# A change to a kernel

A Trainium2 kernel in Tile. Each change is traced through the code before it is run; then its result is given, and at the end why.

## The inputs

From the reference program:

~~~python
D_MODEL = 1024
BATCH = 1
SEQ = 512
DEPTH = 2
CHUNK = 64
HEAD_DIM = 64
ATT_HEADS = 6
ATT_WIDTH = ATT_HEADS * HEAD_DIM
ATT_LEFT_CHUNKS = 8
ATT_BAND = (ATT_LEFT_CHUNKS + 1) * CHUNK
REL_CLIP = 128
CONV_WIDTH = D_MODEL // 4
CONV_KERNEL = 31
RET_HEADS = 6
RET_WIDTH = RET_HEADS * HEAD_DIM
D_MIX = ATT_WIDTH + CONV_WIDTH + RET_WIDTH
D_IN = 3 * ATT_WIDTH + 2 * CONV_WIDTH + 4 * RET_WIDTH
SPLITS = (ATT_WIDTH, 2 * ATT_WIDTH, 3 * ATT_WIDTH,
          3 * ATT_WIDTH + 2 * CONV_WIDTH,
          3 * ATT_WIDTH + 2 * CONV_WIDTH + RET_WIDTH,
          3 * ATT_WIDTH + 2 * CONV_WIDTH + 2 * RET_WIDTH,
          3 * ATT_WIDTH + 2 * CONV_WIDTH + 3 * RET_WIDTH)
D_FF = 4 * D_MODEL
ROPE_BASE = 10000.0
EPS = 1e-6
NEG_INF = -1e30
MLA_HEADS = 6
MLA_NOPE = 64
MLA_ROPE = 32
MLA_V = 64
MLA_Q_LORA = 256
MLA_KV_LORA = 128
NSA_HEADS = 6
NSA_KV_HEADS = 2
NSA_GROUP = NSA_HEADS // NSA_KV_HEADS
NSA_BRANCHES = 3
CMP_LEN = 32
CMP_STRIDE = 16
CMP_HIDDEN = 128
def setup_inputs(seed=0):
    out = dict(first_inputs(seed))
    for name, value in second_inputs(seed + 1).items():
        if name != "x":
            out[name + "_2"] = value
    return out
def setup_inputs(seed=0):
    import zlib
    import numpy as np
    out = dict(_drawn_inputs(seed))
    spreads = {}
    factors = {'norm_mlp_pre': 2.995,
     'norm_mlp_post': 3.146,
     'conv_ln_g': 3.345,
     'conv_ln_b': 3.552,
     'ffn1_norm_2': 8.0,
     'mix_norm_2': 8.0,
     'mla_q_norm_2': 8.0,
     'mla_kv_norm_2': 8.0,
     'nsa_gate_bias_2': 8.0,
     'nsa_cmp_pos_k_2': 8.0,
     'nsa_cmp_w1_k_2': 3.269,
     'nsa_cmp_w2_k_2': 3.128,
     'nsa_cmp_pos_v_2': 14.96,
     'ffn2_norm_2': 8.0,
     'final_norm_2': 8.167}
    for name, (base, spread) in spreads.items():
        noise = np.random.default_rng([zlib.crc32(name.encode()), seed]).standard_normal(out[name].shape)
        drawn = base * np.exp(spread * noise) if base else spread * noise
        out[name] = __import__('jax').numpy.asarray(drawn.astype(out[name].dtype))
    for name, factor in factors.items():
        out[name] = (out[name] * factor).astype(out[name].dtype)
    return out
~~~

## The kernel

This version passes the check below. Parts that the changes do not touch are left out, as marked.

~~~python
from contextlib import ExitStack
import numpy as np
import concourse.bacc as bacc
import concourse.bass as bass
import concourse.tile as tile
from concourse import mybir
from concourse.bass_utils import run_bass_kernel_spmd
from concourse.masks import make_identity
F32 = mybir.dt.float32
F32R = mybir.dt.float32r
I32 = mybir.dt.int32
AF = mybir.ActivationFunctionType
ALU = mybir.AluOpType
AX = mybir.AxisListType
PSUM = bass.MemoryType.PSUM
T = 512
D = 1024
KD = D // 128
NEG = -1e30
EPS = 1e-6
HALVES = ((0, 256), (256, 512))
FULL = ((0, 512),)
FF1 = 32
PARTS1 = ((0, 10), (10, 20), (20, 27), (27, 32))
FF2 = 22
PARTS2 = ((0, 9), (9, 18), (18, 22))
WOUT1_A = (5, 6, 7, 0)
WOUT1_B = (3, 4, 1, 2)
WOUT2_A = (6, 7, 0, 1)
WOUT2_B = (2, 3, 4, 5)
RAW_BUFS = 3
W_BUFS = 4
AHEAD = 2
WARM = 9
SLOTS = 50
MIX1 = dict(b=6, v=8, c=2)
MIX2 = dict(b=6, v=4, w=4, c=2, x=1)
FFN = dict(a=26)
BANKS = dict(d=3, s=2, t=2, o=1)
LAGS = dict(rq=(1, 0, 2, 3), rk=(2, 1, 3, 2), conv=(0, 1, 0, 1), rg=(1, 2, 2, 1), ca=(0, 2, 1, 1), cg=(0, 2, 0, 2),
            aq=(0, 3, 3, 1), ret=(2, 2, 0, 3), att=(2, 1, 3, 1), ak=(1, 3, 2, 2), nq=(1, 1, 1, 2), kc=(3, 2, 1),
            ks=(1, 1), kw=(1, 0, 0, 1), st=(0, 0, 1, 1), cw1=(0, 1, 2, 1), cq=(0, 3), nsa=(1, 1, 2, 1),
            vc=(0, 0, 1, 2), cw2=(2, 2, 3), mla=(2, 0, 0, 3), uv=(0, 1, 2), misc=(2, 0, 2, 1), sbk=(3, 2, 2, 2),
            cmp=(3, 0, 2), nv=(0, 0, 2), ckv=(1, 2, 2), sbq=(2, 1, 2, 1))
ENG0 = dict(wlo="v")
ENG1 = dict(pt0="a", pt1="v", pt2="a", st0="a", st1="a", st2="v", mh="a", y="v", av="a", nm0="a", nm1="v", nm2="v",
# ... lines 47 to 49 left out
CONV_STEP = 2
HEAD1 = 4
HEAD2 = 2
HEAD_STEPS = 2
CHAIN = 2
FACTOR_LAG = 4
# ... lines 56 to 95 left out
class Plan:
    def __init__(self):
        self.chunks, self.pos, self.seq = [], {}, []
    def add(self, blocks):
        cur = None
        for key, width, src in blocks:
            if cur is None or cur[0] + width > 1024:
                cur = [0, []]
                self.chunks.append(cur)
            self.pos[key] = (len(self.chunks) - 1, cur[0], width)
            cur[1].append((cur[0], src))
            cur[0] += width
    def lin(self, name, l, kname, cols):
        self.add(((kname, l, k), len(cols), (name, l, np.arange(128 * k, 128 * k + 128), cols)) for k in range(KD))
class Blank:
    def __getattr__(self, name):
        return self
    def __call__(self, *args, **kwargs):
        return self
    __getitem__ = __enter__ = __call__
    def __exit__(self, *args):
        return False
PAIRS = [(p, h) for p in range(3) for h in range(2)]
JOBS = dict(
# ... lines 120 to 124 left out
def _order(kinds):
    todo = {k: iter(v) for k, v in JOBS.items()}
    return [(k,) + next(todo[k]) for k in kinds.split()]
# ... lines 128 to 135 left out
def _plan():
# ... lines 137 to 139 left out
    def down(key, name, l, part):
        p.add((key + (l, f, o), 128, (name, l, rr(f), rr(o))) for o in range(8) for f in range(*part))
# ... lines 142 to 177 left out
    blank = Blank()
    Prog(blank, blank, ExitStack(), blank, blank, p).run()
    return p
def _pack_weights(chunks, inputs):
    w = np.zeros((len(chunks), 128, 1024), np.float32)
    for i, (n, parts) in enumerate(chunks):
        for off, (name, l, rows, cols) in parts:
            m = inputs[name][l]
            ok = cols >= 0
            if ok.all() and (np.diff(cols) == 1).all() and (np.diff(rows) == 1).all():
                b = m[rows[0]:rows[-1] + 1, cols[0]:cols[-1] + 1]
                w[i, :, off:off + len(cols)] = b
            else:
                for j, c in enumerate(cols):
# ... lines 192 to 194 left out
VEC = {}
def _vec_cols():
    n = 0
    def put(key, cols):
        nonlocal n
        VEC[key] = (n, cols)
        n += cols
# ... lines 202 to 216 left out
NVEC = _vec_cols()
def _pack_vec(inp):
    v = np.zeros((128, NVEC), np.float32)
    def put(key, a):
        o, n = VEC[key]
        v[:, o:o + n] = a
# ... lines 223 to 239 left out
def _bias_master(rel_bias):
    p = np.arange(128)[:, None]
    c = np.arange(512)[None, :]
    idx = np.clip(p + 384 - c, -128, 128) + 128
    m = rel_bias[:, :, idx]
    m[:, :, np.broadcast_to((c >= 448) & (p < 64), idx.shape)] = NEG
    return np.ascontiguousarray(m.astype(np.float32, copy=False))
def _tables():
# ... lines 248 to 257 left out
    for h in range(6):
        lg = np.log1p(-(2.0 ** (-5.0 - h)))
        gq = np.exp((np.arange(T) - 256) * lg)[None]
        gk = np.exp((256 - np.arange(T)) * lg)[None] * 0.125
        r = slice(64 * (h % 2), 64 * (h % 2) + 64)
        ret[h // 2, 0, r] = c64 * gq
        ret[h // 2, 1, r] = s64 * gq
# ... lines 265 to 267 left out
    def rope(rot):
        h = rot // 2
        fr = (f(500000.0) ** (-np.arange(h, dtype=f) / f(h))).astype(f)
        a = (pos[None, :] * fr[:, None]).astype(f).astype(np.float64)
        return np.concatenate([np.cos(a)] * 2, 0), np.concatenate([-np.sin(a), np.sin(a)], 0)
# ... lines 273 to 288 left out
CONSTS = ("ident", "one1", "m256", "m64", "tri", "neg1", "identr", "smask", "vec", "cmpv")
class Normed:
    def __init__(self, prog):
        self.hi, self.lo = ([prog.R(n) for _ in range(KD)] for n in ("hh", "hl"))
        self.rb, self.rt = prog.S(s="rb"), prog.SM("rt")
class Prog:
    def __init__(self, nc, tc, es, A, out, plan):
        self.nc, self.tc, self.A, self.out, self.plan = nc, tc, A, out, plan
        P = lambda n, b, **k: es.enter_context(tc.tile_pool(name=n, bufs=b, **k))
# ... lines 298 to 301 left out
        self.slots = P("s", SLOTS)
# ... lines 303 to 306 left out
        self.turn = 0
        self.pending, self.after = iter(()), iter(())
        self.eng = ENG0
        self.cur, self.loaded, self.live = -1, 0, {}
        self.record = not plan.seq
        if not self.record:
            self.consts()
        else:
            self.__dict__.update(dict.fromkeys(CONSTS, nc))
            self.ones = dict.fromkeys((1024, 256, 128), nc)
    def phase(self, name, **bufs):
        es = ExitStack()
        self.pools = {t: es.enter_context(self.tc.tile_pool(name=self.nm(name + t), bufs=b)) for t, b in bufs.items()}
        return es
    def nm(self, s):
        self.n += 1
        return f"{s}_{self.n}"
    def S(self, dt=F32, s="t"):
        return self.slots.tile([128, 512], dt, tag="s", name=self.nm(s))
    def R(self, s="r"):
        return self.S(F32R, s)
    def AR(self, s="a"):
        return self.pools["a"].tile([128, 512], F32R, tag="a", name=self.nm(s))
    def big(self, dt=F32, s="big"):
        return self.pools["b"].tile([128, 1280], dt, tag="b", name=self.nm(s))
    def V(self, s="v"):
        return self.pools["v"].tile([128, 384], F32, tag="v", name=self.nm(s))
    def W(self, s="w"):
        return self.pools["w"].tile([128, 256], F32, tag="w", name=self.nm(s))
    def SM(self, s="sm"):
        return self.small.tile([128, 32], F32, tag="sm", name=self.nm(s))
    def bank(self, t, w):
        return self.ps[t].tile([128, w], F32, tag=t, name=self.nm("p" + t))
    def pd(self, w=512):
        return self.bank("d", w)
    def psc(self, w=512):
        return self.bank("s", w)
    def ptr(self, w=512):
        return self.bank("t", w)
    def po(self, w=512):
        return self.bank("o", w)
    def pf(self, w=512):
        turns = "".join(t * b for t, b in BANKS.items())
        self.turn = (self.turn + 1) % len(turns)
        return self.bank(turns[self.turn], w)
    def consts(self):
        nc, A = self.nc, self.A
        def c(nm, shape, dt=F32):
            return self.cst.tile(shape, dt, tag=nm, name=nm)
        self.ident = c("ident", [128, 128])
        make_identity(nc, self.ident)
        self.ones = {}
        for d in (1024, 256, 128):
            self.ones[d] = c(f"ones{d}", [128, 1])
            nc.vector.memset(self.ones[d], 1.0 / d)
        self.one1 = c("one1", [128, 1])
        nc.vector.memset(self.one1, 1.0)
        self.m256 = c("m256", [128, 128])
        nc.vector.memset(self.m256, 1.0 / 256)
        self.m64 = c("m64", [128, 128])
        nc.vector.memset(self.m64, 0.0)
        nc.vector.memset(self.m64[0:64, 0:64], 1.0 / 64)
        nc.vector.memset(self.m64[64:128, 64:128], 1.0 / 64)
        self.tri = c("tri", [128, 128], F32R)
        nc.gpsimd.memset(self.tri.bitcast(F32), -1.0)
        nc.gpsimd.affine_select(self.tri, self.tri, pattern=[[-1, 128]], compare_op=ALU.is_ge,
                                fill=0.0, base=0, channel_multiplier=1)
        self.neg1 = c("neg1", [128, 128], F32R)
        nc.gpsimd.memset(self.neg1.bitcast(F32), -1.0)
        self.identr = c("identr", [128, 128], F32R)
        nc.vector.tensor_copy(self.identr, self.ident)
        self.smask = c("smask", [128, 128], F32R)
        nc.gpsimd.memset(self.smask.bitcast(F32), NEG)
        nc.gpsimd.affine_select(self.smask, self.smask, pattern=[[-1, 128]], compare_op=ALU.is_ge,
                                fill=0.0, base=0, channel_multiplier=1)
        nc.scalar.activation(c("warm", [128, 1]), self.one1, AF.Copy)
        ps = self.po(128)
        for _ in range(WARM):
            nc.tensor.matmul(ps, self.m256, self.m256, start=True, stop=True)
        self.vec = c("vec", [128, NVEC])
        nc.sync.dma_start(self.vec, A["vec"])
        self.cmpv = c("cmpv", [128, 4])
    def late_consts(self):
        if not self.record:
            self.nc.sync.dma_start(self.cmpv, self.A["cmpv"])
    def v(self, key, l, j=0, n=1):
        o, _ = VEC[key, l]
        return self.vec[:, o + j:o + j + n]
    def chunk(self, c):
        nc, seq = self.nc, self.plan.seq
        recent = seq[max(0, self.cur + 1 - W_BUFS):self.cur + 1]
        if c not in recent:
            self.cur += 1
            if self.record:
                seq.append(c)
            assert seq[self.cur] == c
        self.fetch(self.cur + 1 + AHEAD)
        return self.live[c]
    def fetch(self, end):
        nc, seq = self.nc, self.plan.seq
        while self.loaded < min(end, len(seq)):
            i = seq[self.loaded]
            self.loaded += 1
            n = self.plan.chunks[i][0]
            raw = self.rawp.tile([128, 1024], F32, tag="raw", name=self.nm("raw"))
            nc.sync.dma_start(raw[:, :n], self.A["w"][i][:, :n])
            h = self.wp.tile([128, 1024], F32R, tag="wh", name=self.nm("wh"))
            lo = self.wp.tile([128, 1024], F32R, tag="wl", name=self.nm("wl"))
            nc.scalar.activation(h[:, :n], raw[:, :n], AF.Copy)
            eng = nc.gpsimd if self.eng["wlo"] == "g" else nc.vector
            eng.tensor_tensor(lo[:, :n], raw[:, :n], h[:, :n].bitcast(F32), op=ALU.subtract)
            self.live[i] = (h, lo, raw)
    def blk(self, key):
        c, o, w = self.plan.pos[key]
        h, lo, _ = self.chunk(c)
        return h[:, o:o + w], lo[:, o:o + w]
    def blk_raw(self, key):
        c, o, w = self.plan.pos[key]
        return self.chunk(c)[2][:, o:o + w]
    def dense(self, ps, keys, rh, rl, t0=0, t1=512, first=True, last=True):
        mm, n = self.nc.tensor.matmul, len(keys)
        for j, key in enumerate(keys):
            h, lo = self.blk(key)
            mm(ps, h, rh[j][:, t0:t1], start=first and j == 0, stop=False)
            mm(ps, h, rl[j][:, t0:t1], start=False, stop=False)
            mm(ps, lo, rh[j][:, t0:t1], start=False, stop=last and j == n - 1)
    def lin(self, name, l, hd, bank=None):
        ps = (bank or self.pd)()
        self.dense(ps, [(name, l, k) for k in range(KD)], hd.hi, hd.lo)
        return ps
    def lin_tok(self, name, l, hd, width, tt, banks, sink):
        mm = self.nc.tensor.matmul
        ps = {t: b(width) for t, b in zip(tt, banks)}
        for k in range(KD):
            wh, wl = self.blk((name, l, k))
            for t in tt:
                s = slice(128 * t, 128 * t + 128)
                mm(ps[t], hd.hi[k][:, s], wh, start=k == 0, stop=False)
                mm(ps[t], hd.lo[k][:, s], wh, start=False, stop=False)
                mm(ps[t], hd.hi[k][:, s], wl, start=False, stop=k == KD - 1)
            self.step()
        def end():
            for t in tt:
                sink(t, ps[t], hd.rt[:, t:t + 1])
        return end
    def scaled(self, ps, hd, s="sc"):
        t = self.S(s=s)
        self.nc.vector.tensor_tensor(t, ps, hd.rb, op=ALU.mult)
        return t
    def open_mix(self, tok, names, l, hd, sink, halves):
        name, width = tok
        ps, ends = [self.pd() for _ in names], []
        for t0, t1 in HALVES if halves else FULL:
            ends.append(self.lin_tok(name, l, hd, width, range(t0 // 128, t1 // 128),
                                     (self.psc, self.pd) if halves and t0 == 0 else (self.psc, self.ptr) * 2, sink))
            for p, nm in zip(ps, names):
                self.dense(p[:, t0:t1], [(nm, l, k) for k in range(KD)], hd.hi, hd.lo, t0, t1)
                self.step()
            self.drain()
# ... lines 466 to 468 left out
    def copy(self, kind, dst, src, scale=None):
        nc, e = self.nc, self.eng[kind]
        if e == "a":
            nc.scalar.activation(dst, src, AF.Identity, scale=1.0 if scale is None else scale)
        elif scale is None:
            (nc.vector if e == "v" else nc.gpsimd).tensor_copy(dst, src)
        else:
            (nc.vector if e == "v" else nc.gpsimd).tensor_scalar(dst, src, scale, None, op0=ALU.mult)
    def hi(self, dst, src, scale=1.0):
        self.nc.scalar.activation(dst, src, AF.Copy, scale=scale)
    def lo(self, dst, src, hi, scale=None):
        if scale is None:
            self.nc.vector.tensor_tensor(dst, src, hi.bitcast(F32), op=ALU.subtract)
        else:
            self.nc.vector.scalar_tensor_tensor(dst, src, scale, hi.bitcast(F32), op0=ALU.mult, op1=ALU.subtract)
    def split(self, src, scale=None, s="sp"):
        h, l = self.R(s + "h"), self.R(s + "l")
        self.hi(h, src, 1.0 if scale is None else scale)
        self.lo(l, src, h, scale)
        return h, l
    def movings(self, src, scale=None):
        out = []
        for half in range(2):
            a, b = slice(64 * half, 64 * half + 64), slice(64 - 64 * half, 128 - 64 * half)
            m, lo = self.R("mh"), self.R("ml")
            self.nc.gpsimd.memset(lo[b].bitcast(F32), 0.0)
            self.hi(m[a], src[a], 1.0 if scale is None else scale)
            self.copy("mh", m[b], src[a], scale)
            self.lo(lo[a], src[a], m[a], scale)
            out.append((m, lo))
        return out
    def qk(self, ps, st, mv, c, stop=True):
        m, lo = mv
        self.nc.tensor.matmul(ps, st, m[:, c], start=True, stop=False)
        self.nc.tensor.matmul(ps, st, lo[:, c], start=False, stop=stop)
    def still(self, src, half, scale=None):
        a, b = slice(64 * half, 64 * half + 64), slice(64 - 64 * half, 128 - 64 * half)
        s = self.R("st")
        self.hi(s[a], src[a], 1.0 if scale is None else scale)
        self.lo(s[b], src[a], s[a], scale)
        return s
    def rstd(self, pc, n):
        nc = self.nc
        v, y, a = (self.SM(x)[:, :n] for x in "vya")
        yi = y.bitcast(I32)
        nc.vector.tensor_scalar(v, pc, EPS, None, op0=ALU.add)
        nc.vector.tensor_scalar(yi, v.bitcast(I32), 1, None, op0=ALU.logical_shift_right)
        nc.vector.tensor_scalar(yi, yi, -1, 0x5F3759DF, op0=ALU.mult, op1=ALU.add)
        for _ in range(3):
            nc.vector.tensor_tensor(a, y, y, op=ALU.mult)
            nc.vector.scalar_tensor_tensor(a, a, -0.5, v, op0=ALU.mult, op1=ALU.mult)
            nc.vector.scalar_tensor_tensor(y, a, 1.5, y, op0=ALU.add, op1=ALU.mult)
        return y
    def bcast_rows(self, y, nt, g, bank=None):
        nc = self.nc
        bt = self.S(s="bt")
        nc.vector.tensor_copy(
            bt[:, :nt * 128].rearrange("p (n r) -> p n r", n=nt * g),
            y.rearrange("p (n o) -> p n o", o=1).to_broadcast([128, nt * g, 128 // g]))
        rb = (bank or self.ptr)(nt * 128)
        for t in range(nt):
            s = slice(128 * t, 128 * t + 128)
            nc.tensor.transpose(rb[:, s], bt[:, s], self.ident)
        return rb
    def mean_rstd(self, accs, d, t0=0, t1=512, bank=None):
        nc, nt = self.nc, (t1 - t0) // 128
        pc = (bank or self.ptr)(nt)
        for t in range(nt):
            for i, acc in enumerate(accs):
                nc.tensor.matmul(pc[:, t:t + 1], acc[:, t0 + 128 * t:t0 + 128 * t + 128], self.ones[d],
                                 start=i == 0, stop=i == len(accs) - 1)
        return self.rstd(pc, nt)
    def rms_bcast(self, accs, d, t0=0, t1=512, bank=None):
        return self.bcast_rows(self.mean_rstd(accs, d, t0, t1, bank), (t1 - t0) // 128, 1, bank)
    def add_sq(self, acc, x, first):
        nc = self.nc
        if first:
            nc.scalar.activation(acc, x, AF.Square)
            return
        t = self.S(s="sq")
        w = t[:, :acc.shape[-1]]
        nc.scalar.activation(w, x, AF.Square)
        nc.vector.tensor_tensor(acc, acc, w, op=ALU.add)
    def gained(self, x, g, hd, k, t0=0, t1=512):
        s, g = slice(t0, t1), g[:, k:k + 1]
        self.nc.scalar.activation(hd.hi[k][:, s], x[:, s], AF.Identity, scale=g)
        self.nc.vector.scalar_tensor_tensor(hd.lo[k][:, s], x[:, s], g, hd.hi[k][:, s].bitcast(F32),
                                            op0=ALU.mult, op1=ALU.subtract)
    def factor_parts(self, hd, accs, lag=0):
        for _ in range(lag):
            yield
        y = self.mean_rstd(accs, 1024, bank=self.po)
        self.nc.vector.tensor_copy(hd.rt[:, 0:4], y)
        yield
        yield
        self.nc.scalar.activation(hd.rb, self.bcast_rows(y, 4, 1, self.po), AF.Copy)
    def factor(self, hd, accs):
        for _ in self.factor_parts(hd, accs):
            pass
    def softmax(self, scores, master, gate=None, negated=True):
        nc = self.nc
        st = self.SM("st")
        P = self.big(s="P")
        P = [P[:, o:o + 128 * (qt + 1)] for qt, o in enumerate((0, 128, 384, 768))]
# ... lines 573 to 592 left out
        nc.vector.reciprocal(r, st[:, 4:8])
        if gate is not None:
            nc.vector.tensor_tensor(r, r, gate, op=ALU.mult)
        for qt in range(4):
            self.copy(f"nm{qt}", P[qt], P[qt], r[:, qt:qt + 1])
        return self.transpose_p(P)
    KOFF = (0, 512, 896, 1152)
    def key_parts(self, t):
        return [t[:, o:o + 512 - 128 * kt] for kt, o in enumerate(self.KOFF)]
    def transpose_p(self, P):
        nc = self.nc
        out = self.big(s="pt")
        for kts in ((0,), (1,), (2, 3)):
            pt, o = self.ptr(), 0
            for kt in kts:
                for qt in range(kt, 4):
                    nc.tensor.transpose(pt[:, o:o + 128], P[qt][:, 128 * kt:128 * kt + 128], self.ident)
                    o += 128
            a = self.KOFF[kts[0]]
            self.copy(f"pt{kts[0]}", out[:, a:a + o], pt[:, :o])
        return self.key_parts(out)
    def pipeline(self, jobs):
        going = []
        def advance():
            for entry in list(going):
                kind, job, stage, wait = entry
                if wait:
                    entry[3] -= 1
                elif next(job, self) is self:
                    going.remove(entry)
                else:
                    entry[2:] = stage + 1, (LAGS.get(kind, ()) + (0,) * 32)[stage + 1]
# ... lines 625 to 630 left out
    def pv(self, po, v, o, pts, start=True, stop=True):
        for kt in range(4):
            for i, pt in enumerate(pts):
                a = 64 * i
                self.nc.tensor.matmul(po[a:a + 64, 128 * kt:512], v[kt][:, o + a:o + a + 64], pt[kt],
                                      start=start and kt == 0, stop=stop and kt == 3, skip_group_check=True)
    def mix1(self, l, hd, halves):
        nc, A = self.nc, self.A
# ... lines 639 to 641 left out
        def v_sink(dst):
            def sink(t, ps, r):
                dst[t] = self.V("v")
                self.copy("av", dst[t], ps, r)
            return sink
        def rotated(nm, p):
# ... lines 648 to 650 left out
            for a, b in ((0, 32), (32, 0), (64, 96), (96, 64)):
                nc.sync.dma_start(sw[a:a + 32], raw[b:b + 32])
            nc.sync.dma_start(ct, A["ret"][p, j])
            nc.sync.dma_start(sn, A["ret"][p, j + 1])
            yield
            nc.vector.tensor_tensor(raw, raw, ct, op=ALU.mult)
# ... lines 657 to 663 left out
        def retention(p, half):
# ... lines 665 to 667 left out
            for kts in ((0,), (1,), (2, 3)):
                ps, o = self.psc(), 0
                for kt in kts:
                    n = 512 - 128 * kt
                    self.qk(ps[:, o:o + n], k[:, 128 * kt:128 * kt + 128], q, slice(128 * kt, 512))
                    o += n
                a = self.KOFF[kts[0]]
# ... lines 675 to 698 left out
        def gate_ret(p):
            ps = self.lin(("w_in", "rg", p), l, hd)
            g, th = self.scaled(ps, hd), self.S(s="th")
            nc.scalar.activation(th, g, AF.Tanh, scale=0.5)
            nc.vector.scalar_tensor_tensor(th, th, 1.0, g, op0=ALU.add, op1=ALU.mult)
            yield
            y = ys.pop(p)
            nc.vector.scalar_tensor_tensor(y, y, 0.5, th, op0=ALU.mult, op1=ALU.mult)
            mix[5 + p] = self.split(y, s="mr")
        th, cy = {}, {}
        def conv_gate(p):
            ps = self.lin(("w_in", "cg", p), l, hd)
            th[p] = self.scaled(ps, hd)
            nc.scalar.activation(th[p], th[p], AF.Tanh, scale=0.5)
            nc.vector.scalar_tensor_tensor(th[p], th[p], 1.0, hd.rb, op0=ALU.add, op1=ALU.mult)
            yield
        def conv_in(p):
            ps = self.lin(("w_in", "ca", p), l, hd)
            y = cy[p] = self.pools["c"].tile([128, 544], F32, tag="cy", name=self.nm("cy"))
            nc.gpsimd.memset(y[:, 0:30], 0.0)
            nc.vector.scalar_tensor_tensor(y[:, 30:542], ps, 0.5, th.pop(p), op0=ALU.mult, op1=ALU.mult)
            yield
        def conv():
# ... lines 722 to 735 left out
            mm(mu, self.m256, s, start=True, stop=True)
            acc = self.S(s="acc")
            for p in range(2):
                nc.vector.tensor_tensor(cs[p], cs[p], mu, op=ALU.subtract)
                self.add_sq(acc, cs[p], p == 0)
            yield
            rb = self.rms_bcast([acc], 256)
            z = []
            for p in range(2):
# ... lines 745 to 756 left out
        def values():
            self.lin_tok(("w_in", "av"), l, hd, 384, range(4), (self.pd, self.pd, self.psc, self.ptr), v_sink(av))()
            yield
        aq, ak = {}, {}
        def att_q(p):
            ps = self.lin(("w_in", "aq", p), l, hd)
            ps = self.scaled(ps, hd)
            aq[p] = [self.still(ps, i, 0.125) for i in range(2)]
            yield
        def att_k(p):
            ps = self.lin(("w_in", "ak", p), l, hd)
            ak[p] = self.movings(self.scaled(ps, hd))
            yield
        def attention(p, half):
            q, k = aq[p][half], ak[p][half]
            master = self.S(s="mst")
            nc.sync.dma_start(master, A["bias"][l, 2 * p + half])
            def scores(qt, ps):
                self.qk(ps, q[:, 128 * qt:128 * qt + 128], k, slice(0, 128 * (qt + 1)))
            pts[p, half] = yield from self.softmax(scores, master, negated=False)
            yield
            if half == 0:
# ... lines 779 to 783 left out
        def out(o):
            ps = self.pd()
            self.dense(ps, [("wo1", l, k, o) for k in WOUT1_A], [mix[k][0] for k in WOUT1_A],
                       [mix[k][1] for k in WOUT1_A])
            f.append(self.S(s="f"))
            nc.scalar.activation(f[o], ps, AF.Copy)
            yield
# ... lines 791 to 796 left out
    def tail(self, keys_of, rh, rl, sink, done, halves):
        for t0, t1 in HALVES if halves else FULL:
            for i, o in enumerate(range(8) if t0 == 0 else reversed(range(8))):
                ps = self.pf(t1 - t0)
                self.dense(ps, keys_of(o), rh, rl, t0, t1)
                sink(i, o, ps, t0, t1)
                self.step()
            self.drain()
            self.pending = done(t0, t1)
        if not halves:
            self.drain()
    def step(self):
        next(self.pending, None)
    def drain(self):
        for _ in self.pending:
            pass
        self.pending, self.after = self.after, iter(())
    def post_norm1(self, xs, f, g_post, g_next):
        nc = self.nc
        acc, last, acc2, hd = self.S(s="acc"), self.S(s="last"), self.S(s="acc2"), Normed(self)
        def sink(i, o, ps, t0, t1):
            s = slice(t0, t1)
            nc.vector.tensor_tensor(f[o][:, s], ps, f[o][:, s], op=ALU.add)
            if i < 7:
                self.add_sq(acc[:, s], f[o][:, s], i == 0)
            else:
                nc.scalar.activation(last[:, s], f[o][:, s], AF.Square)
# ... lines 824 to 841 left out
    def residual2(self, xs, scale, g_next, final=False):
        nc = self.nc
        acc = self.S(s="acc")
        hd = None if final else Normed(self)
        def sink(i, o, ps, t0, t1):
            s = slice(t0, t1)
            nc.vector.scalar_tensor_tensor(xs[o][:, s], ps, scale, xs[o][:, s], op0=ALU.mult, op1=ALU.add)
            if not final:
                self.gained(xs[o], g_next, hd, o, t0, t1)
            self.add_sq(acc[:, s], xs[o][:, s], i == 0)
# ... lines 852 to 865 left out
    def ffn(self, parts, head, names, l, hd, evict, partial):
        act = {}
        n = len(parts)
        def up(i):
# ... lines 870 to 884 left out
            for f in todo:
                act[f] = evict(*[banks[nm, f] if f in first else self.lin((nm, f), l, hd, bank=self.pf)
                                 for nm in names])
        def down(i, last=False):
            fs = range(*parts[i])
            args = (lambda o: [(("d", names[0]), l, f, o) for f in fs]), [act[f][0] for f in fs], [act[f][1] for f in fs]
            if last:
                return args
            for o in range(8):
                ps = self.pf()
                self.dense(ps, args[0](o), *args[1:])
                partial(i, o, ps)
            for f in fs:
                del act[f]
# ... lines 899 to 902 left out
    def layer1(self, l, xs, hd, g_after, halves):
        nc = self.nc
        with self.phase("mixa", **MIX1):
            self.eng = ENG1
            mix, f = self.mix1(l, hd, halves)
            sink, done, hd = self.post_norm1(xs, f, self.v("norm_mix_post", l, 0, 8), self.v("norm_mlp_pre", l, 0, 8))
            self.tail(lambda o: [("wo1", l, k, o) for k in WOUT1_B], [mix[k][0] for k in WOUT1_B],
                      [mix[k][1] for k in WOUT1_B], sink, done, True)
        with self.phase("ffna", **FFN):
            self.eng = ENG0
            f = [None] * 8
            def evict(ps):
                r = self.S(s="relu")
                nc.vector.scalar_tensor_tensor(r, ps, 0.0, hd.rb, op0=ALU.max, op1=ALU.mult)
                nc.scalar.activation(r, r, AF.Square)
                h, lo = self.act("ah"), self.act("al")
                self.hi(h, r)
                self.lo(lo, r, h)
                return h, lo
            def partial(i, o, ps):
                if i == 0:
                    f[o] = self.S(s="f")
                    nc.scalar.activation(f[o], ps, AF.Copy)
                else:
                    nc.vector.tensor_tensor(f[o], ps, f[o], op=ALU.add)
            args = self.ffn(PARTS1, HEAD1, ["up"], l, hd, evict, partial)
            sink, done, after = self.post_norm1(xs, f, self.v("norm_mlp_post", l, 0, 8), g_after)
            self.tail(*args, sink, done, True)
        return after
    def ffn2(self, i, l, xs, hd, g_after, head, final=False):
        nc = self.nc
        def evict(pg, pu):
            g, u, th, h, lo = self.scaled(pg, hd), self.S(s="u"), self.S(s="th"), self.act("ah"), self.act("al")
            nc.vector.scalar_tensor_tensor(u, pu, 0.5, hd.rb, op0=ALU.mult, op1=ALU.mult)
            nc.scalar.activation(th, g, AF.Tanh, scale=0.5)
            nc.vector.scalar_tensor_tensor(g, th, 1.0, g, op0=ALU.add, op1=ALU.mult)
            nc.vector.tensor_tensor(g, g, u, op=ALU.mult)
            self.hi(h, g)
            self.lo(lo, g, h)
            return h, lo
        def partial(_, o, ps):
            nc.vector.scalar_tensor_tensor(xs[o], ps, 0.5, xs[o], op0=ALU.mult, op1=ALU.add)
        with self.phase("ffnb", **FFN):
            self.eng = ENG0
            args = self.ffn(PARTS2, head, [f"g{i}", f"u{i}"], l, hd, evict, partial)
# ... lines 948 to 950 left out
    def mix2(self, l, hd, xs, kept):
# ... lines 952 to 956 left out
        def stick_in(nm, p):
            opened[p][nm[2]] = self.lin(("w_in_2", nm, p), l, hd)
            self.stick_side(opened[p], nm[2], hd)
            yield
        def values():
            nx["v"] = {}
            self.lin_tok(("w_in_2", "nv"), l, hd, 256, range(4), (self.pd, self.pd, self.psc, self.ptr),
                         self.values_to(nx["v"]))()
            yield
        def out(o):
            if o == 0:
                for j in range(8):
                    xs[j] = self.S(s="x")
                    nc.sync.dma_start(xs[j], kept[j])
            ps = self.pd()
            self.dense(ps, [("wo2", l, k, o) for k in WOUT2_A], [mix[k][0] for k in WOUT2_A],
                       [mix[k][1] for k in WOUT2_A])
            nc.vector.tensor_tensor(xs[o], ps, xs[o], op=ALU.add)
            yield
# ... lines 976 to 987 left out
    def values_to(self, dst):
        def sink(t, ps, r):
            dst[t] = self.W("v")
            self.copy("sv", dst[t], ps, r)
        return sink
    def stick_side(self, opened, nm, hd):
        ps = self.scaled(opened[nm], hd)
        opened[nm] = [self.still(ps, half) for half in range(2)] if nm == "k" else self.movings(ps, 0.125)
    def stick(self, hd, mix, sv, p, opened):
# ... lines 997 to 1003 left out
        def first(kt):
            n, zs = 512 - 128 * kt, []
            for half in range(2):
                ps = (self.psc, self.ptr)[half]()
                z = ps[:, :n]
                self.qk(z, ks[half][:, 128 * kt:128 * kt + 128], qs[half], slice(128 * kt, 512))
                e = self.S(s="e")[:, :n]
                i = nc.scalar.activation(e, z, AF.Abs)
                if p == 0 and kt == 3 and half == 0:
                    with self.tc.issue_after(i.ins):
                        i = nc.scalar.preload_act_table_set("natural_log_exp_and_others")
                    with self.tc.issue_after(i.ins):
                        nc.scalar.activation(e, e, AF.Exp, scale=-1.0)
                else:
# ... lines 1018 to 1027 left out
        def second(kt, zs):
            n = 512 - 128 * kt
            for half, ps in enumerate(zs):
                for j in range(3, kt - 1, -1):
                    w = self.tri if j == kt else self.neg1
                    for t in sp[half]:
                        mm(ps[:, 128 * (j - kt):n], w, t[j], start=False, stop=False, skip_group_check=True)
                mm(ps[:, 0:128], self.identr, self.smask, start=False, stop=True, skip_group_check=True)
                a[kt, half] = self.S(s="a")[:, :n]
                self.last_exp = nc.scalar.activation(a[kt, half], ps[:, :n], AF.Exp)
        def third(kt):
            if kt == 3:
                a["po"] = self.po()
            po = a["po"]
            for half in range(2):
                r = slice(64 * half, 64 * half + 64)
                o = 128 * p + 64 * half
                mm(po[r, 128 * kt:512], sv[kt][:, o:o + 64], a.pop((kt, half)), start=kt == 3, stop=kt == 0,
                   skip_group_check=True)
# ... lines 1047 to 1060 left out
    def latent(self, l, hd, cx, nm, i=None):
# ... lines 1062 to 1064 left out
        t = self.scaled(ps, hd)
        if not i:
            cx["raw", nm] = [], self.S(s="acc")
        raw, acc = cx["raw", nm]
        self.add_sq(acc, t, not raw)
        raw.append(t)
        yield
        if i == 0:
            return
        rb = self.rms_bcast([acc], 128 * len(raw), bank=self.pd)
        gain = "mla_kv_norm_2" if i is None else "mla_q_norm_2"
        out = cx[nm] = []
# ... lines 1077 to 1079 left out
    def misc(self, l, hd, cx):
        nc, A = self.nc, self.A
        rope = cx["rope"] = self.S(s="rope")
        nc.sync.dma_start(rope, A["rope"][2])
        master = cx["master"] = self.S(s="causal")
        nc.sync.dma_start(master, A["causal"])
        ps = self.scaled(self.lin(("w_in_2", "misc"), l, hd), hd)
        kp, kpl = cx["kp"] = self.R("kp"), self.R("kpl")
        t1, t2 = self.S(s="t1"), self.S(s="t2")
# ... lines 1089 to 1092 left out
        gt = self.S(s="gt")
        with self.tc.issue_after(self.last_exp.ins):
            nc.scalar.activation(gt, ps, AF.Tanh, bias=hb[:, 0:1], scale=0.5)
        nc.vector.tensor_tensor(t1[64:96], t1[64:96], t2[64:96], op=ALU.add)
# ... lines 1097 to 1100 left out
        for t in range(4):
            s = slice(128 * t, 128 * t + 128)
            nc.tensor.transpose(pgt[:, s], gt[:, s], self.ident)
        cx["gates"] = self.pools["c"].tile([128, 4, 18], F32, tag="gates", name=self.nm("gates"))
        nc.vector.tensor_scalar(cx["gates"], pgt.rearrange("p (t c) -> p t c", t=4)[:, :, 96:114], 0.5, 0.5,
                                op0=ALU.mult, op1=ALU.add)
    def mla_values(self, l, cx):
# ... lines 1108 to 1110 left out
        wh, wl = self.blk(("ukv_v", l))
        for t in range(4):
            ps = self.pd(384)
            s = slice(128 * t, 128 * t + 128)
            mm(ps, ckv[0][:, s], wh, start=True, stop=False)
            mm(ps, ckv[1][:, s], wh, start=False, stop=False)
# ... lines 1117 to 1121 left out
    def mla_head(self, l, cx, mix, hh):
# ... lines 1123 to 1126 left out
        if half == 0:
            pk = self.pd()
            self.dense(pk, [("ukv_k", l, p)], [cx["ckv"][0][0]], [cx["ckv"][0][1]])
            for i in range(2):
                h, lo = self.R("kh"), self.R("kl")
                r = slice(64 * i, 64 * i + 64)
                self.hi(h[0:64], pk[r])
                self.lo(lo[0:64], pk[r], h[0:64])
                for t, kp in zip((h, lo), cx["kp"]):
                    nc.sync.dma_start(t[64:96].bitcast(F32), kp[64:96].bitcast(F32))
                cx["k"][2 * p + i] = h, lo
        kh, kl = cx["k"].pop(hh)
# ... lines 1139 to 1141 left out
        t1, t2 = self.S(s="t1"), self.S(s="t2")
# ... lines 1143 to 1150 left out
        def scores(qt, ps):
            n, s = 128 * (qt + 1), slice(128 * qt, 128 * qt + 128)
            mm(ps, qh[0:96, s], kh[0:96, :n], start=True, stop=False)
            mm(ps, qh[0:96, s], kl[0:96, :n], start=False, stop=False)
            mm(ps, ql[0:96, s], kh[0:96, :n], start=False, stop=True)
        cx["pt", half] = yield from self.softmax(scores, cx["master"])
        yield
        if half == 0:
# ... lines 1159 to 1162 left out
    def nsa_in(self, l, hd, nx, nm, p=None):
        nc, A = self.nc, self.A
        if not nx:
            nx["ct"], nx["sn"], nx["q"], nx["x"] = self.S(s="ct"), self.S(s="sn"), {}, {}
            nc.sync.dma_start(nx["ct"], A["rope"][0])
            nc.sync.dma_start(nx["sn"], A["rope"][1])
            for t in (nx["ct"], nx["sn"]):
                nc.vector.tensor_tensor(t, t, hd.rb, op=ALU.mult)
# ... lines 1171 to 1174 left out
        else:
# ... lines 1176 to 1179 left out
            for a, b in ((0, 8), (8, 0), (64, 72), (72, 64)):
                nc.sync.dma_start(sw[a:a + 8], raw[b:b + 8])
            yield
            nc.vector.tensor_tensor(raw, raw, nx["ct"], op=ALU.mult)
# ... lines 1184 to 1190 left out
        else:
            nat = self.split(raw, s="nat")
            o, _ = VEC["pos_" + nm[0], l]
            pos = self.vec[:, o:o + 16]
            x = nx["x"][nm[0]] = self.pools["x"].tile([128, 2, 2, 512], F32R, tag="x", name=self.nm("xs"))
            for i in range(2):
                for g in range(2):
                    r = slice(64 * g, 64 * g + 64)
                    nc.sync.dma_start(x[0:64, i, g, 0:496].bitcast(F32), nat[i][r, 0:496].bitcast(F32))
                    nc.sync.dma_start(x[64:128, i, g, 0:496].bitcast(F32), nat[i][r, 16:512].bitcast(F32))
                    if i == 0:
                        self.hi(x[:, i, g, 496:512], pos)
# ... lines 1203 to 1227 left out
    def compressed(self, l, nx, nm):
# ... lines 1229 to 1245 left out
        else:
# ... lines 1247 to 1253 left out
            for cp in range(2):
                for gr in range(2):
                    r = slice(64 * cp + 32 * gr, 64 * cp + 32 * gr + 32)
                    nc.vector.tensor_copy(vc[r, cp, 64 * gr:64 * gr + 64], pv[r])
        yield
    def compressed_attention(self, nx, cx):
        nc, A = self.nc, self.A
# ... lines 1261 to 1263 left out
        for i in range(2):
            s = self.S(s="cm")
            nc.sync.dma_start(s[:, 0:384], A["cmpm"][:, 384 * i:384 * i + 384])
            for j in range(2):
                qt = 2 * i + j
# ... lines 1269 to 1298 left out
        nc.gpsimd.memset(cp[64:128, 512:1024], 0.0)
        for i in range(2):
            pt = self.ptr()
            for j in range(2):
                c = slice(128 * j, 128 * j + 128)
                nc.tensor.transpose(pt[:, c], ss[i][:, 192 * j:192 * j + 128], self.ident)
                c = slice(256 + 128 * j, 384 + 128 * j)
                nc.tensor.transpose(pt[0:64, c], ss[i][:, 192 * j + 128:192 * j + 192], self.ident)
            a, b = slice(256 * i, 256 * i + 256), slice(512 + 256 * i, 768 + 256 * i)
            nc.scalar.activation(cp[:, a], pt[:, 0:256], AF.Copy)
            nc.scalar.activation(cp[0:64, b], pt[0:64, 256:512], AF.Copy)
    def nsa_head(self, nx, cx, mix, p, br, g):
        mm = self.nc.tensor.matmul
        q, k, v = nx["q"][p, g], nx[br][g], nx["v"]
        def scores(qt, ps):
            self.qk(ps, q[:, 128 * qt:128 * qt + 128], k, slice(0, 128 * (qt + 1)))
        nx["pt", br, g] = yield from self.softmax(scores, cx["master"], cx["gates"][:, :, 3 * (3 * g + p) + 1 + br])
        yield
        if g == 0:
            return
        if br == 0:
            nx["po"] = self.po()
            mm(nx["po"], nx["vc"][:, p % 2, :], nx["cp"][:, 512 * (p // 2):512 * (p // 2) + 512], start=True, stop=False,
               skip_group_check=True)
        self.pv(nx["po"], v, 128 * br, [nx.pop(("pt", br, i)) for i in range(2)], False, br == 1)
        if br == 1:
            mix[3 + p] = self.split(nx["po"], s="mn")
    def layer2(self, l, xs, hd, g_after, final):
        nc = self.nc
        hd = self.ffn2(1, l, xs, hd, self.v("mix_norm_2", l, 0, 8), 0 if l else HEAD2)
        with self.phase("mixb", **MIX2):
            self.eng = ENG2
            kept = []
            for t in xs:
                kept.append(self.dram.tile([128, 512], F32, tag="xd", name=self.nm("xd")))
                nc.sync.dma_start(kept[-1], t)
            mix = self.mix2(l, hd, xs, kept)
            sink, done, hd = self.residual2(xs, 1.0, self.v("ffn2_norm_2", l, 0, 8))
            self.tail(lambda o: [("wo2", l, k, o) for k in WOUT2_B], [mix[k][0] for k in WOUT2_B],
                      [mix[k][1] for k in WOUT2_B], sink, done, False)
        return self.ffn2(2, l, xs, hd, g_after, 0, final)
    def run(self):
        nc = self.nc
        xs, hd, acc = [self.S(s="x") for _ in range(KD)], Normed(self), self.S(s="acc")
        g = self.v("norm_mix_pre", 0, 0, 8)
        for t0, t1 in HALVES:
            c = slice(t0, t1)
            for k in range(KD):
                nc.sync.dma_start(xs[k][:, c], self.A["x"][k][:, c])
                if t0 == 0 and k % 2 == 0:
                    self.fetch(1 + k // 2)
                self.gained(xs[k], g, hd, k, t0, t1)
                self.add_sq(acc[:, c], xs[k][:, c], k == 0)
        self.late_consts()
        self.factor(hd, [acc])
        hd = self.layer1(0, xs, hd, self.v("norm_mix_pre", 1, 0, 8), False)
        hd = self.layer1(1, xs, hd, self.v("ffn1_norm_2", 0, 0, 8), True)
        hd = self.layer2(0, xs, hd, self.v("ffn1_norm_2", 1, 0, 8), False)
        self.layer2(1, xs, hd, self.v("final_norm_2", 0, 0, 8), True)
        self.drain()
def _arrays(inputs, plan):
    t = _tables()
    return {
        "w": _pack_weights(plan.chunks, inputs),
        "vec": _pack_vec(inputs),
        "bias": _bias_master(inputs["attn_rel_bias"]),
        "x": np.ascontiguousarray(inputs["x"][0].T.reshape(KD, 128, T)),
        **t,
    }
def kernel(**inputs):
    inputs = {k: np.asarray(v) for k, v in inputs.items()}
    plan = _plan()
    arrays = _arrays(inputs, plan)
    nc = bacc.Bacc("TRN2", target_bir_lowering=False, num_devices=1)
    A = {k: nc.dram_tensor(f"in_{k}", v.shape, mybir.dt.from_np(v.dtype), kind="ExternalInput").ap()
         for k, v in arrays.items()}
    out = nc.dram_tensor("out", (KD, 128, T), F32, kind="ExternalOutput").ap()
    with tile.TileContext(nc) as tc, ExitStack() as es:
        Prog(nc, tc, es, A, out, plan).run()
    r = run_bass_kernel_spmd(nc, [{f"in_{k}": v for k, v in arrays.items()}], core_ids=[0])
    y = r.results[0]["out"]
    return np.ascontiguousarray(np.asarray(y).reshape(D, T).T).reshape(1, T, D)
~~~

## The check

Each version is built for the chip and then run in the instruction-level simulator with its race detector on. The run must end, and the outputs must be finite and agree with the reference within bounds. A version can fail by a data race, a semaphore race, a deadlock, NaN or inf, wrong values, a read of memory that it has not written, or a refusal by the build. The simulator fills memory that was never written with NaN and refuses most reads of bytes that still belong to an earlier tile. Tile gives a tile its slot at its first write; tiles of one tag take their slots in the order in which the code first writes them, while other ready work may be reordered; a deadlock over slots is found when the kernel is built.

## Change 1, to the kernel above

~~~diff
--- before.py
+++ after.py
@@ -1,4 +1,4 @@
-from contextlib import ExitStack
+from contextlib import ExitStack, contextmanager
 import numpy as np
 import concourse.bacc as bacc
 import concourse.bass as bass
@@ -349,6 +349,21 @@
         turns = "".join(t * b for t, b in BANKS.items())
         self.turn = (self.turn + 1) % len(turns)
         return self.bank(turns[self.turn], w)
+    @contextmanager
+    def in_order(self):
+        if self.record:
+            yield
+            return
+        seen = self.nc.cur_bb.bb.instructions
+        n, last = len(seen), {}
+        yield
+        for i in list(seen[n:]):
+            if i.engine == mybir.EngineType.PE:
+                continue
+            if i.engine in last:
+                self.tc.add_manual_dep(i, last[i.engine], mybir.DependencyInfo(
+                    mybir.DependencyClass.NoSync, mybir.DependencyReason.DATA), reason="in_order")
+            last[i.engine] = i.name
     def consts(self):
         nc, A = self.nc, self.A
         def c(nm, shape, dt=F32):
@@ -384,7 +399,6 @@
         for _ in range(WARM):
             nc.tensor.matmul(ps, self.m256, self.m256, start=True, stop=True)
         self.vec = c("vec", [128, NVEC])
-        nc.sync.dma_start(self.vec, A["vec"])
         self.cmpv = c("cmpv", [128, 4])
     def late_consts(self):
         if not self.record:
@@ -1341,15 +1355,28 @@
         nc = self.nc
         xs, hd, acc = [self.S(s="x") for _ in range(KD)], Normed(self), self.S(s="acc")
         g = self.v("norm_mix_pre", 0, 0, 8)
-        for t0, t1 in HALVES:
-            c = slice(t0, t1)
+        def load(k, t0, t1):
+            nc.sync.dma_start(xs[k][:, t0:t1], self.A["x"][k][:, t0:t1])
+        def use(k, t0, t1):
+            self.gained(xs[k], g, hd, k, t0, t1)
+            self.add_sq(acc[:, t0:t1], xs[k][:, t0:t1], k == 0)
+        (a, b), (c, d) = HALVES
+        with self.in_order():
+            load(0, a, b)
+            if not self.record:
+                nc.sync.dma_start(self.vec, self.A["vec"])
             for k in range(KD):
-                nc.sync.dma_start(xs[k][:, c], self.A["x"][k][:, c])
-                if t0 == 0 and k % 2 == 0:
+                if k:
+                    load(k, a, b)
+                if k % 2 == 0:
                     self.fetch(1 + k // 2)
-                self.gained(xs[k], g, hd, k, t0, t1)
-                self.add_sq(acc[:, c], xs[k][:, c], k == 0)
-        self.late_consts()
+                use(k, a, b)
+            for k in range(KD):
+                load(k, c, d)
+                if k == 0:
+                    self.fetch(5)
+                    self.late_consts()
+                use(k, c, d)
         self.factor(hd, [acc])
         hd = self.layer1(0, xs, hd, self.v("norm_mix_pre", 1, 0, 8), False)
         hd = self.layer1(1, xs, hd, self.v("ffn1_norm_2", 0, 0, 8), True)
~~~

### Trace

1. The diff, hunk by hunk.
- Import: adds `contextmanager`.
- `in_order`: new context manager. It walks the instructions recorded in its body, skips PE, and chains each engine's instructions with NoSync edges. It touches no memory.
- `consts`: drops `nc.sync.dma_start(self.vec, A["vec"])`; the tile `vec` ([128, NVEC]) stays.
- `run`: the loop over HALVES becomes two loops over k. The `vec` load comes after the first x load, `fetch(5)` is new at k = 0 of the second half, and `late_consts` moves to that place. It touches the tiles `xs`, `hd.hi`, `hd.lo`, `acc`, the `sq` scratch tiles of `add_sq`, `vec`, `cmpv`, and the tags `raw`, `wh`, `wl`.

2. Is `vec` written before it is read? `g = self.v("norm_mix_pre", 0, 0, 8)` only makes a slice. In order, the body is `load(0, a, b)`, the `vec` DMA, then `fetch(1)` and `use(0, 0, 256)`. The first read of `g[:, k:k + 1]` is in `gained`, after the DMA in program order, so the dependency is tracked. The guard `if not self.record` only spares the planning pass, where everything is Blank and `VEC` still gives offsets. Nothing printed in `consts` reads `vec`. Closed by the DMA standing ahead of `use(0, a, b)`.

3. Is every half of x loaded once? First loop: k = 0 was loaded beforehand, and `if k: load(k, a, b)` covers 1 to 7 for columns 0:256. Second loop: `load(k, c, d)` covers 0 to 7 for columns 256:512. The inner names a, b, c, d are (0, 256) and (256, 512), and `c` is not rebound later in `run`. `use` passes `k == 0` to `add_sq`, so each half of `acc` starts with a Square write at k = 0 and adds for 1 to 7. The columns are disjoint and complete. `cmpv` is loaded once, at k = 0 of the second loop, inside the guard in `late_consts`; its readers come after `run`'s prologue. This closes.

4. What does `in_order` chain? `seen` is the current block's list, `n` its length on entry. After the body, each non-PE instruction `i` gets `add_manual_dep(i, last[i.engine], ...)`. `issue_after` in the same kernel also puts the edge on the later instruction towards an earlier one, so `i` follows its predecessor on the same engine. The edges point backwards in program order, so by themselves they form no cycle. Their effect is that ACT, DVE and SP must each be scheduled exactly in written order over this body. Whether the list read is live is builder behaviour; the code is written on the footing that `seen[n:]` yields the new instructions.

5. The weight fetches under that order. `self.loaded` starts at 0. In the first loop k = 0, 2, 4, 6 call `fetch(1)` to `fetch(4)`, loading seq entries 0 to 3. In the second loop `fetch(5)` at k = 0 loads entry 4. Each entry writes one `raw`, one `wh` and one `wl` tile: the DMA on SP, `nc.scalar.activation(h[:, :n], ...)` on ACT, and the subtract on DVE (`ENG0 = dict(wlo="v")`).

6. Does `raw` have room for the fifth? With RAW_BUFS = 3, entry 3 follows the release of entry 0 and entry 4 that of entry 1. Unless read through `blk_raw`, those raws are finished by the ACT copy and DVE subtract of the same entry, all earlier in the chains. So the SP DMA for entry 4 need not block.

7. Does `wh` have room for the fifth? The `wp` pool's bufs line is left out. Two printed facts bear on it. `chunk` treats a chunk as still held when it is in `seq[max(0, self.cur + 1 - W_BUFS):self.cur + 1]`, a window of exactly W_BUFS = 4; moving to entry cur+1 is what lets cur-3 go. That is the bookkeeping of four slots.

8. Space cross-check, per partition: `s` 50 x 2048 = 102400; `raw` 3 x 4096 = 12288; FFN's `a` 26 x 2048 = 53248; sum 167936. Two tags of 4 x 4096 add 32768: 200704. Seven [128,128] constants add 3584: 204288, plus `vec` and small tiles. The Trainium skill's SBUF page gives about 208 KiB usable (about 212,800). Five buffers would give 167936 + 40960 + 3584 = 212480, leaving about 350 bytes for `vec`, the `sm` tiles (128 bytes each), `ones` and `cmpv`. The `hd.rt`, v, y and a tiles alone use four `sm` slots if held at once. Six buffers are 220672 and do not fit. Four is the count that fits the printed constants.

9. So entry 4's `h` write takes the slot of entry 0's `wh`. Who frees that one? Its release depends on all its accessors, and these include the matmuls of the first projections in `layer1(0, ..., False)`. `halves` is False, so `open_mix` uses FULL: `dense(p[:, t0:t1], ..., 0, 512)` reads `rh[j][:, 0:512]`, and `lin_tok` runs over `range(0, 4)`, reading token tiles 2 and 3 as well. Either way accessors of chunk 0 read columns 256:512 of `hd.hi` and `hd.lo`.

10. Who writes those columns? `use(k, c, d)`, through `gained`: `nc.scalar.activation(hd.hi[k][:, s], ...)` on ACT and the subtract on DVE. In the second loop at k = 0 the written order is `load(0, c, d)`, `self.fetch(5)`, `late_consts`, `use(0, c, d)`. Hence on ACT, entry 4's `h` copy stands directly ahead of `hd.hi[0][:, 256:512]`, and the chain forbids passing it.

11. Follow the cycle: ACT `h` of entry 4 waits for the `wh` slot of entry 0; that slot waits for chunk 0's matmuls; those wait for `hd.hi[k][:, 256:512]`; those ACT writes wait, by the NoSync edge, for ACT `h` of entry 4. DVE has the same cycle through `wl`. Could anything else free a slot? Entries 1 to 3 are likewise read only by matmuls after the prologue, which is full width. No.

12. Why did four fetches not block before? Entries 0 to 3 fill exactly four slots, and the next fetch came from `chunk` when `cur` = 2 (`fetch(5)`), after the prologue. Without edges a blocked copy could also be overtaken by ready ACT work. The new edges remove that escape and the new `fetch(5)` puts the blocked copy inside them.

13. Weighing: `vec`, x, `acc` and `cmpv` close. The cycle over the `wh`/`wl` slots is met on every schedule, given four buffers and effective edges, and shows while Tile allocates slots. The remaining doubt is the unseen pool line and whether the instruction list is live. The forecast is a deadlock found at build.

Verdict before the run: it deadlocks (chance of passing: 13 in 100).

### Result

The version deadlocked.

~~~text
DeadlockException: Deadlock detected!
Tile wh_49_228 (needed by I-230, InstActivation from kernel.py::429) is waiting for a slot of tag 'wh' of pool 'wts' (bufs=4); all of that tag's slots are held by wh_30_158, wh_34_174, wh_39_192, wh_44_210.
Tile raw_79_454 (needed by I-455, InstDMACopy from kernel.py::426) is waiting for a slot of tag 'raw' of pool 'raw' (bufs=3); all of that tag's slots are held by raw_48_226, raw_73_394, raw_76_424.
If the tiles on a line above must be live at the same time, raise bufs= for their tag or give some of them another tag.
  line 1403, in kernel: with tile.TileContext(nc) as tc, ExitStack() as es:
~~~

## Trying a fix

Steps 9 to 11 found it: `wh_49_228` is entry 4, behind the four holders ending in `wh_44_210`. Its copy, I-230, blocks the ACT chain. `raw_48_226`, held for that copy, makes the `raw_79_454` line secondary. The repair takes `self.fetch(5)` outside the ordered body.

~~~diff
--- before.py
+++ after.py
@@ -1375,7 +1375,7 @@
                 load(k, c, d)
                 if k == 0:
-                    self.fetch(5)
                     self.late_consts()
                 use(k, c, d)
+        self.fetch(5)
         self.factor(hd, [acc])
         hd = self.layer1(0, xs, hd, self.v("norm_mix_pre", 1, 0, 8), False)
~~~

Entry 4's copy and subtract get no manual edges, so the second-half writes of `hd.hi` and `hd.lo` can run, chunk 0's matmuls can finish, and its `wh` and `wl` slots come free. The fetch still stands ahead of chunk 0's readers in the code, so its copy must be overtaken by ready work. The three raw slots then hold entries 2 to 4 at most. A second cycle among the remaining edges is possible but none is visible. Chance of passing: 85 in 100.

The patched version passed the check.

The patch cures the fault for the check: the pass confirms that `self.fetch(5)` can stand right after the ordered body; it was not run on a chip. The fifth fetch stays early but gives up its place ahead of most second-half x loads. The forecast's "hold entries 2 to 4 at most" is false beyond that moment: in the failing run `raw_73_394` and `raw_76_424`, first written later, held slots beside `raw_48_226`.

## Why change 1 failed

The deciding rule is the slot rule: a tile whose tag has all its slots held waits for a release, and a release waits for all accessors of the older tile. Before the change no manual edge lay between the prologue's ScalarE writes. The fifth fetch came from `chunk`, after the prologue in the code, so ready writes of `hd.hi` did not stand behind a copy that waited for a slot.

On a chip. The build stops while the instructions are being ordered, so no program exists and nothing reaches a chip.

The trace in hindsight. The verdict before the run was right, and steps 9 to 11 decided it with the right cause. Step 11 has one false phrase: entries 1 to 3 are "read only by matmuls after the prologue". `fetch` itself also reads each `wh`, through `h[:, :n].bitcast(F32)` in the subtract; that read ends early and frees nothing.

Step 7's four slots were inferred, because the pool line is left out; the message prints `bufs=4`. Whether `in_order` catches the new instructions, left open in steps 4 and 13, is supported by the deadlock and by the pass of the patched version, which has the fifth fetch outside the block. Step 11's parallel cycle through `wl` is not in the message. Step 6 holds: `raw_48_226` got its slot.

To carry over. When instructions are pinned to written order per engine, count the tiles of each tag first written inside the pinned stretch, together with those still held when it begins, against `bufs`. If one is over, check whether the release of a slot depends on an instruction pinned behind the write that waits.
